# A change to a kernel

A Trainium2 kernel in raw Bass. Each change is traced through the code before it is run; then its result is given, and at the end why.

## The inputs

From the reference program:

~~~python
D_MODEL = 1024
BATCH = 1
SEQ = 256
DEPTH = 2
NSA_HEADS = 8
NSA_KV_GROUPS = 2
NSA_HPG = NSA_HEADS // NSA_KV_GROUPS
NSA_HEAD_DIM = 64
NSA_WIDTH = NSA_HEADS * NSA_HEAD_DIM
NSA_KV_WIDTH = NSA_KV_GROUPS * NSA_HEAD_DIM
NSA_N_KV = 6
CMP_BLOCK = 32
CMP_STRIDE = 16
SEL_BLOCK = 64
SEL_TOP_N = 16
WINDOW = 512
NSA_QBLOCK = 64
POOL_WINDOWS = (2, 4, 8, 16)
POOL_GROUPS = len(POOL_WINDOWS)
POOL_WIDTH = D_MODEL - NSA_WIDTH
POOL_GROUP_DIM = POOL_WIDTH // POOL_GROUPS
A_IN = NSA_WIDTH + NSA_N_KV * NSA_KV_WIDTH + 3 * NSA_HEADS + POOL_WIDTH
GLA_HEADS = 4
GLA_KEY_WIDTH = D_MODEL // 2
GLA_VAL_WIDTH = D_MODEL
GLA_DK = GLA_KEY_WIDTH // GLA_HEADS
GLA_DV = GLA_VAL_WIDTH // GLA_HEADS
GLA_GATE_RANK = 16
GLA_TAU = 16.0
GLA_CHUNK = 64
C_IN = 2 * GLA_KEY_WIDTH + 2 * GLA_VAL_WIDTH + GLA_GATE_RANK
D_FF = 4 * D_MODEL
N_EVEN = (DEPTH + 1) // 2
N_ODD = DEPTH // 2
ALPHA = (2 * DEPTH) ** 0.25
BETA = (8 * DEPTH) ** -0.25
LN_EPS = 1e-5
MASK_VALUE = -1e30
DEPTH_2 = 1
def setup_inputs(seed=0):
    out = dict(first_inputs(seed))
    for name, value in second_inputs(seed + 1).items():
        if name != "x":
            out[name + "_2"] = value
    return out
def setup_inputs(seed=0):
    import zlib
    import numpy as np
    out = dict(_drawn_inputs(seed))
    spreads = {}
    factors = {'a_cmp_pos': 8.0,
     'a_cmp_b1': 21.903,
     'c_gate_b': 5.487,
     'dn_norm_g_2': 2.846,
     'sgu_ln_g_2': 6.026,
     'sgu_ln_b_2': 37.303,
     'spatial_b_2': 2.9,
     'router_group_b_2': 6.204,
     'router_expert_b_2': 32.968,
     'ln2_b_2': 2.858}
    for name, (base, spread) in spreads.items():
        noise = np.random.default_rng([zlib.crc32(name.encode()), seed]).standard_normal(out[name].shape)
        drawn = base * np.exp(spread * noise) if base else spread * noise
        out[name] = __import__('jax').numpy.asarray(drawn.astype(out[name].dtype))
    for name, factor in factors.items():
        out[name] = (out[name] * factor).astype(out[name].dtype)
    return out
~~~

## The kernel

This version passes the check below. Parts that the changes do not touch are left out, as marked.

~~~python
from contextlib import ExitStack
import concourse.bass as bass
from concourse import mybir
ALU = mybir.AluOpType
ACT = mybir.ActivationFunctionType
AX = mybir.AxisListType
F32 = mybir.dt.float32
BF16 = mybir.dt.bfloat16
F32R = mybir.dt.float32r
P = 128
T = 256
TT = T // P
D = 1024
KT = D // P
BANK = 512
PIECE = 2048
W = 256
RING = 3
PARTS = 3
# ... lines 20 to 26 left out
NFF = 16
NEXP = 16
# ... lines 29 to 34 stand in the diff
LEVELS = 7
def build(nc, A, out):
    def bc(ap, shape):
        return ap.broadcast_to(shape)
    with ExitStack() as ctx:
        def sb(name, shape, dt=F32):
            return ctx.enter_context(nc.sbuf_tensor(name, shape, dt))
        sems = {}
        def S(name):
            if name not in sems:
                sems[name] = ctx.enter_context(nc.semaphore(name))
            return sems[name]
        PS = ctx.enter_context(nc.psum_tensor("PS", [P, 8, BANK], F32))
        ring = sb("ring", [P, RING, PIECE])
        w_hi = sb("w_hi", [P, PARTS, PIECE], F32R)
        w_lo = sb("w_lo", [P, PARTS, PIECE], F32R)
        xt = sb("xt", [P, TT, D])
        x_both = sb("x_both", [P, 2, KT, T], F32R)
        x_hi, x_lo = x_both[:, 0], x_both[:, 1]
# ... lines 54 to 57 left out
        ident = sb("ident", [P, P])
# ... lines 59 to 76 left out
        def narrow_view(t, name):
            o, n = NARROW[name]
# ... lines 79 to 85 stand in the diff
        in_group = sb("in_group", [P, TT, GROUPS], BF16)
        first = sb("first", [P, 1], mybir.dt.int32)
# ... lines 88 to 100 left out
        expert = sb("expert", [P, 13584], F32R)
# ... lines 102 to 180 left out
        s_y = carve(0, 8, T)
        u_u, u_v = carve(DB, TT, D), carve(13324, TT, D)
# ... lines 183 to 191 stand in the diff
        e_PT = expert[:, 12288:13568].rearrange("p (s n) -> p s n", s=SLOT_TILES)
        e_cl = expert[:, 13568:13584].rearrange("p (t a e) -> p t a e", t=TT, a=2)
        e_sg, e_h = carve(13584, 2, T), carve(14096, 2, T)
        e_lg = carve(14608, TT, 20)
        e_sm = carve(14656, 16, TT, 4)
        e_el = carve(14784, TT, 16)
        e_c = carve(14816, SLOT_TILES, PER_GROUP)
        e_of = carve(14836, 4, GROUPS)
        r_hi, r_lo = ((expert[:, 6144 + i * D:6144 + (i + 1) * D], o[:, KT // 2:].rearrange("p k n -> p (k n)")) for i, o in enumerate((o_hi, o_lo)))
        e_hi, e_lo = (t[:, 0:TT] for t in (o_hi, o_lo))
        def by_k(ap):
            return ap.rearrange("p (k q) -> p k q", k=KT)
        chunks = []
        def cols(pre, src, c0, n, first=0):
# ... lines 206 to 208 left out
        def paired(pre, src, c0, n, first=0):
# ... lines 210 to 212 left out
        def rowsof(pre, src, r0, n, first=0):
# ... lines 214 to 248 left out
        for hb in range(2):
# ... lines 250 to 254 left out
            else:
                paired("gs", wi, UV + 3072, 4)
                paired("uv", wi, UV + 1024 + 2 * W, 2, 6)
        paired("uv", wi, UV, 4)
# ... lines 259 to 285 stand in the diff
        split = [name for name, _ in chunks if name != "cmp_w1"]
        part = {name: m for m, name in enumerate(split)}
        first_expert = [name[0] for name, _ in chunks].index("gu")
        slots = [n % RING for n in range(first_expert)]
# ... lines 290 to 292 left out
        before = []
        for n, slot in enumerate(slots):
            before.append(held.get(slot))
            held[slot] = n
        def ring_at(n):
# ... lines 298 to 304 stand in the diff
            return t[:, n, :].rearrange("p (k n) -> p k n", k=KT)
        def rowview(t, n):
            return t[:, n, :].rearrange("p (k n) -> p k n", k=2)
        def arrived(eng, name):
            s, v = landed[name]
            eng.wait_ge(S(f"weights{s}"), v)
        use, used = {}, [0] * 8
# ... lines 312 to 315 left out
        def claim(pe, name, bank):
            n = used[bank]
            used[bank] += 1
            use[name] = bank, n
            if n:
                pe.wait_ge(S(f"evac{bank}"), n)
            return PS[:, bank, :]
        def close(ins, name, chunk=None):
            bank, n = use[name]
            ins.then_inc(S(f"full{bank}"), 1)
            pieces_for[name] = reached[0]
            filled_by[name] = len(filled)
            if chunk is not None:
                release[chunk] = f"full{bank}", n + 1
        def full(eng, name):
            bank, n = use[name]
            eng.wait_ge(S(f"full{bank}"), n + 1)
            return PS[:, bank, :]
        def evacuated(ins, name):
            ins.then_inc(S(f"evac{use[name][0]}"), 1)
        def read_out(eng, name):
            bank, n = use[name]
            eng.wait_ge(S(f"evac{bank}"), n + 1)
# ... lines 339 to 344 left out
        def _(pe):
            passed = [0]
            mm = nc.tensor.matmul
            def flat(ap):
                return ap.rearrange("p a b -> p (a b)")
            def spent(ins, chunk):
                passed[0] += 1
                ins.then_inc(S("w_spent"), 1)
                release[chunk] = "w_spent", passed[0]
            def take(chunk):
                m = part[chunk]
                reached[0] = m + 1
                pe.wait_ge(S("pieces_split"), m + 1)
                return m % PARTS
            def take_high(chunk):
                m = part[chunk]
                reached[0] = m + 1
                pe.wait_ge(S("hi_split"), m + 1)
                return m % PARTS
            def take_low(chunk):
                pe.wait_ge(S("pieces_split"), part[chunk] + 1)
            def high_products(out, w, x, token, first):
                for i in range(2):
                    a, b = (x[i], w) if token else (w, x[i])
                    mm(out, a, b, start=first and i == 0, stop=False, skip_group_check=True)
            def low_product(out, w, x, token, last):
                a, b = (x[0], w) if token else (w, x[0])
                return mm(out, a, b, start=False, stop=last, skip_group_check=True)
# ... lines 373 to 493 left out
                def rounded(t, b):
                    if (t, b) == (0, 1):
                        pe.wait_ge(S("x_hi"), l + 1)
                    else:
                        pe.wait_ge(S("x_hi_direct"), 3 * l + 2 * t + b + (t == 0))
# ... lines 499 to 581 left out
            def advance(steps, n=None):
                for i, _ in enumerate(steps):
                    if i + 1 == n:
                        return
# ... lines 586 to 724 left out
            def gathered(out, r, k, slots, first):
                for t in range(TT):
# ... lines 727 to 824 stand in the diff
                        claim(pe, ("m5", t, half), out_bank(t, half))
                    out = PS[:, out_bank(t, half), :]
                    for s in tiles:
                        read_out(pe, ("y", s, half))
                        for i, y in enumerate(e_y[s]):
# ... lines 830 to 836 stand in the diff
            for j in range(4):
# ... lines 838 to 1266 left out
            def kept_busy(n):
                for _ in range(n):
                    mm(PS[:, 5, :].rearrange("p (a b) -> p a b", a=4), identb[:], maskb[:].unsqueeze(1).broadcast_to([P, 4, P]), start=True, stop=True)
# ... lines 1270 to 1273 left out
            router_logits(1)
            kept_busy(1)
# ... lines 1276 to 1324 stand in the diff
                advance(gate_up(e, 0))
# ... lines 1326 to 1334 stand in the diff
                    last_down(t, half)
                    spread(t, (SLOT_TILES - 1,), last=True, halves=(half,))
# ... lines 1337 to 1339 left out
        def _(ve):
            v = nc.vector
            steps = [0]
            def after(ins):
                steps[0] += 1
                ins.then_inc(S("vec_step"), 1)
                ve.wait_ge(S("vec_step"), steps[0])
            pieces = [0]
            def split_ahead(n, ahead=PARTS - 1):
                while pieces[0] < min(n + ahead, len(split)):
                    m = pieces[0]
                    pieces[0] += 1
                    ve.wait_ge(S("hi_split"), m + 1)
                    v.tensor_tensor(w_lo[:, m % PARTS], ring_at(index[split[m]]), w_hi[:, m % PARTS].bitcast(F32), ALU.subtract)\
                        .then_inc(S("pieces_split"), 1)
            def bank(name, ahead=PARTS - 1):
                split_ahead(pieces_for[name], ahead)
                return full(ve, name)
# ... lines 1358 to 1360 left out
            def flat(ap):
                return ap.rearrange("p a b -> p (a b)")
# ... lines 1363 to 1443 left out
            v.memset(cst[:, 0:1], LN_EPS)
            v.memset(cst[:, 1:2], NORM_EPS)
# ... lines 1446 to 1454 stand in the diff
                v.memset(a_kk[64 * g:64 * g + 64, 1 - g], 0.0)
                v.memset(a_kc[64 * g:64 * g + 64, 1 - g], 0.0)
# ... lines 1457 to 1459 left out
            halves = [slice(h * PIECE // 2, (h + 1) * PIECE // 2) for h in range(2)]
            ve.wait_ge(S("first_weights"), 16)
            v.tensor_copy(w_hi[:, 0, halves[0]], ring[:, 0, halves[0]]).then_inc(S("first_hi"), 1)
            for h in range(2):
# ... lines 1464 to 1467 left out
                ve.wait_ge(S("hi_split" if h else "first_hi"), 1)
# ... lines 1469 to 1636 left out
                evacuated(v.tensor_copy(flat(c_S[:, 2 * j:2 * j + 2]), ps), ("gu", j))
# ... lines 1638 to 1880 left out
            def sm(i, n=4):
                return e_sm[:, i, :, 0:n]
# ... lines 1883 to 1894 left out
            grp = e_el.rearrange("p t (g j) -> p t g j", g=4)
# ... lines 1896 to 1927 stand in the diff
            v.tensor_tensor(sm(11), sm(11), one(12), ALU.mult)
            after(v.reciprocal(sm(14, 1), sm(14, 1)))
            after(v.tensor_tensor(sm(8), sm(8), sm(11), ALU.add))
# ... lines 1931 to 1979 stand in the diff
            a = nc.scalar.activation
            steps = [0]
            def after(ins):
                steps[0] += 1
                ins.then_inc(S("act_step"), 1)
                act.wait_ge(S("act_step"), steps[0])
            pieces = [0]
            def split_ahead(n, ahead=PARTS - 1):
                while pieces[0] < min(n + ahead, len(split)):
# ... lines 1989 to 1991 left out
                    if m >= PARTS:
                        sem, value = release[split[m - PARTS]]
                        act.wait_ge(S(sem), value)
                    a(w_hi[:, m % PARTS], ring_at(index[split[m]]), ACT.Copy).then_inc(S("hi_split"), 1)
            def bank(name, ahead=PARTS - 1):
                split_ahead(pieces_for[name], ahead)
                return full(act, name)
# ... lines 1999 to 2004 left out
            def flat(ap):
                return ap.rearrange("p a b -> p (a b)")
# ... lines 2007 to 2328 left out
            for j in range(4):
                ps = bank(("gT", j))
                a(flat(x_hi[:, 2 * j:2 * j + 2]), ps, ACT.Copy).then_inc(S("gated_hi"), 1)
            for j in range(4):
                ps = bank(("yT", j)).rearrange("p (k t) -> p k t", k=4)
                a(o_hi[:, 4 * (j // 2):4 * (j // 2) + 4, j % 2 * P:(j % 2 + 1) * P], ps, ACT.Copy).then_inc(S("y_hi"), 1)
# ... lines 2335 to 2337 left out
            def rounded_r(t):
                act.wait_ge(S("xt_ready"), 4 * TT + t + 1)
                a(r_hi[t], xt[:, t], ACT.Copy).then_inc(S("r_hi"), 1)
# ... lines 2341 to 2345 left out
            turned_half(0, 0)
# ... lines 2347 to 2352 stand in the diff
            n_norm[0] += 1
# ... lines 2354 to 2411 stand in the diff
            gp = nc.gpsimd
            steps = [0]
            def after(ins):
                steps[0] += 1
                ins.then_inc(S("pool_step"), 1)
                pool.wait_ge(S("pool_step"), steps[0])
# ... lines 2418 to 2420 left out
            def load_affine(n, rows=gb):
                for i in range(2):
                    gp.dma_start(rows[:, i, :], AFF[n][i].unsqueeze(0).broadcast_to([P, D])).then_inc(S("affine"), 16)
# ... lines 2424 to 2430 left out
            gp.tensor_copy(identb[:], ident[:]).then_inc(S("identity"), 1)
# ... lines 2432 to 2496 left out
            gp.dma_start(gw2[16:17, :], A["c_gate_b"]).then_inc(S("gate_w"), 16)
# ... lines 2498 to 2514 left out
            gp.dma_start(u_w, A["spatial_w_2"][0].rearrange("g t s -> t g s")).then_inc(S("sp_w"), 16)
            pool.wait_ge(S("sp_w"), 16)
            gp.affine_select(out=u_w, in_=u_w, compare_op=ALU.is_ge, fill=0.0, base=0, pattern=[[0, 8], [-1, P]],
                             channel_multiplier=1).then_inc(S("sp_w_masked"), 1)
# ... lines 2519 to 2525 stand in the diff
            for t in range(TT):
                sp.dma_start(xt[:, t], A["x"][0, t * P:(t + 1) * P, :]).then_inc(S(f"x_in{t}"), 16)
            def load_vectors():
                sp.wait_ge(S("rows_zero"), 1)
                loads = []
                def load(dst, src):
                    loads.append(sp.dma_start(dst, src).then_inc(S("vectors"), 16))
# ... lines 2533 to 2545 left out
            def load_small():
                def load(dst, src, done="small"):
                    sp.dma_start(dst, src).then_inc(S(done), 16)
# ... lines 2549 to 2558 left out
                load(brt[:, 4:20], A["router_expert_b_2"].broadcast_to([P, 16]))
# ... lines 2560 to 2567 stand in the diff
                else:
# ... lines 2569 to 2582 stand in the diff
                        sp.wait_ge(S(f"full{cmp_used[0]}"), cmp_used[1] + 1)
                if n == 0:
                    (_, src, _), = parts
                    for h, name in enumerate(("first_weights", "weights0")):
                        dst = ring[:, 0, h * PIECE // 2:(h + 1) * PIECE // 2].rearrange("p (k n) -> p k n", n=W)
# ... lines 2588 to 2594 stand in the diff
                        load_expert(what, e, k0, kn, ring_at(n), first_group)
                    continue
                for where, src, (k, c) in parts:
# ... lines 2598 to 2602 left out
                    sp.dma_start(dst, src).then_inc(S(f"weights{slots[n]}"), 16)
# ... lines 2604 to 2629 left out
~~~

## The check

Each version is built for the chip and then run in the instruction-level simulator with its race detector on. The run must end, and the outputs must be finite and agree with the reference within bounds. A version can fail by a data race, a semaphore race, a deadlock, NaN or inf, wrong values, a read of memory that it has not written, or a refusal by the build. The simulator fills memory that was never written with NaN and refuses most reads of bytes that still belong to an earlier tile.

## Change 1, to the kernel above

~~~diff
--- before.py
+++ after.py
@@ -29,6 +29,7 @@
 GROUPS = 4
 PER_GROUP = NEXP // GROUPS
 SLOT_TILES = GROUPS + 1
+STEPS = SLOT_TILES * PER_GROUP
 VECTORS = 16 * 14
 SMALL = 16 * 8
 FIRST_SMALL = 16 * 3
@@ -79,7 +80,7 @@
             return t[:, o:o + KT * n].rearrange("p (k n) -> p k n", n=n)
         slot_no = sb("slot_no", [P, SLOT_TILES * P])
         counts = sb("counts", [P, 2, GROUPS])
-        shifts = sb("shifts", [P, GROUPS, GROUPS])
+        moved_by = sb("moved_by", [P, GROUPS])
         start_of = sb("start_of", [P, GROUPS], BF16)
         trib = sb("trib", [P, P], BF16)
         onesb = sb("onesb", [P, P], BF16)
@@ -183,9 +184,10 @@
         u_w, u_wT = carve(DB + 2048, 8, P), carve(DB + 3072, 8, P)
         s_abT = carve(11276, T)
         xs_hi, xs_lo = (expert[:, o:o + KT * 3 * P].rearrange("p (k n) -> p k n", k=KT) for o in (0, 3072))
-        e_y = [(x_hi[:].rearrange("p (t h) n -> p t h n", t=TT)[:, i].rearrange("p h n -> p (h n)"),
-                x_lo[:].rearrange("p (t h) n -> p t h n", t=TT)[:, i].rearrange("p h n -> p (h n)")) for i in range(TT)]
-        e_y += [(expert[:, o:o + D], expert[:, o + D:o + 2 * D]) for o in (6144, 8192, 10240)]
+        in_x = [(x_hi[:].rearrange("p (t h) n -> p t h n", t=TT)[:, i].rearrange("p h n -> p (h n)"),
+                 x_lo[:].rearrange("p (t h) n -> p t h n", t=TT)[:, i].rearrange("p h n -> p (h n)")) for i in range(TT)]
+        in_arena = [(expert[:, o:o + D], expert[:, o + D:o + 2 * D]) for o in (6144, 8192, 10240)]
+        e_y = [in_arena[0], in_x[0], in_x[1], in_arena[1], in_arena[2]]
         e_P = expert[:, 8192:9472].rearrange("p (t n) -> p t n", t=TT)
         e_xT = carve(10240, KT, T)
         e_lT = carve(14864, P, p=20)
@@ -259,27 +261,19 @@
         paired("yd", A["w_dn_out_2"][0], 0, 4)
         paired("yg", A["w_sgu_out_2"][0], 0, 4)
         rowsof("sout", A["w_out_2"][0], 0, 4)
-        for e in range(NEXP):
+        for e in range(STEPS):
             for h in range(2):
-                ks = [(KT // 2 * h, KT // 2)] if (e, h) != (0, 0) else [(0, 2), (2, 2)]
-                chunks.append((("gu", 2 * e + h), [(what, (e, k0), (kn, W)) for k0, kn in ks for what in ("gate", "up")]))
+                chunks.append((("gu", 2 * e + h), [(what, (e, KT // 2 * h), (KT // 2, W)) for what in ("gate", "up")]))
             if e:
                 chunks.append((("ed", e - 1), [("down", (e - 1, 0), (2, D))]))
-        chunks.append((("ed", NEXP - 1), [("down", (NEXP - 1, 0), (2, D))]))
-        def place(largest, g):
-            i = (g - largest) % GROUPS
-            return i + 1 if i else 0
-        def tiles_of(e):
-            return (0, 1) if e < PER_GROUP else (e // PER_GROUP + 1,)
+        chunks.append((("ed", STEPS - 1), [("down", (STEPS - 1, 0), (2, D))]))
+        def tile_of(e):
+            return e // PER_GROUP
         def slot_x(x_, xs, s):
             return x_[:, :, s * P:(s + 1) * P] if s < TT else xs[:, :, (s - TT) * P:(s - TT + 1) * P]
-        last_of = [PER_GROUP * (i + 1) - 1 for i in range(GROUPS - 1)] + [NEXP - 2]
-        def parity(e, s):
-            return s if s < TT else e % 2
-        def h_count(e, s):
-            return sum(len(tiles_of(i)) for i in range(e)) + (s == 1) + 1
+        last_of = [PER_GROUP * (i + 1) - 1 for i in range(SLOT_TILES - 1)] + [STEPS - 2]
         def y_bank(s, half):
-            return 4 + 2 * (s if s < TT else s % 2) + half
+            return 4 + 2 * (s % 2) + half
         def out_bank(t, half):
             return ((6, 7), (0, 2))[t][half]
         index = {name: n for n, (name, _) in enumerate(chunks)}
@@ -298,7 +292,7 @@
             return ring[:, slots[n], :] if slots[n] < RING else ring_e[:, 0:PIECE]
         landed, count = {}, [0] * (RING + 1)
         for n, (name, parts) in enumerate(chunks):
-            count[slots[n]] += 32 if name == ("gu", 0) else 16 * len(parts)
+            count[slots[n]] += 16 * len(parts)
             landed[name] = slots[n], count[slots[n]]
         release = {}
         def colview(t, n):
@@ -727,98 +721,78 @@
                     ins = mm(out, r[t][:, k * P:(k + 1) * P], e_P[:, t, slots], start=first and t == 0, stop=t == TT - 1, skip_group_check=True)
                 return ins
             def gate_up(e, half):
-                if (e, half) == (0, 0):
-                    n = part[("gu", 0)] % PARTS
-                    pe.wait_ge(S("first_high"), 1)
+                s = tile_of(e)
+                n = take_high(("gu", 2 * e + half))
+                wh, wl = (w[:, n, :].rearrange("p (u k n) -> p k u n", u=2, k=KT // 2) for w in (w_hi, w_lo))
+                xh, xl = slot_x(x_hi, xs_hi, s), slot_x(x_lo, xs_lo, s)
+                ps = PS[:, use[("gu", e)][0], :] if half else claim(pe, ("gu", e), e % 2)
+                ps = ps.rearrange("p (u n) -> p u n", u=2)
+                if e == 0:
+                    for what in ("x0h", "x0l"):
+                        read_out(pe, (what, half))
+                for k in range(KT // 2):
+                    high_products(ps, wh[:, k], tuple(t[:, KT // 2 * half + k, :] for t in (xh, xl)), True, (half, k) == (0, 0))
+                yield
+                take_low(("gu", 2 * e + half))
+                for k in range(KT // 2):
+                    ins = low_product(ps, wl[:, k], (xh[:, KT // 2 * half + k, :],), True, half == 1 and k == KT // 2 - 1)
+                if half:
+                    close(ins, ("gu", e), ("gu", 2 * e + 1))
                 else:
-                    n = take_high(("gu", 2 * e + half))
-                wh, wl = (w[:, n, :].rearrange("p (u k n) -> p k u n", u=2, k=KT // 2) for w in (w_hi, w_lo))
-                tiles = tiles_of(e)
-                todo = [(low, s) for low in range(2) for s in tiles] if e == 0 else [(low, s) for s in tiles for low in range(2)]
-                for low, s in todo:
-                    if low:
-                        ps = PS[:, use[("gu", e, s)][0], :]
-                        if s == tiles[0]:
-                            take_low(("gu", 2 * e + half))
-                    else:
-                        ps = PS[:, use[("gu", e, s)][0], :] if half else claim(pe, ("gu", e, s), parity(e, s) + 2 * (e == 1))
-                    ps = ps.rearrange("p (u n) -> p u n", u=2)
-                    xh, xl = slot_x(x_hi, xs_hi, s), slot_x(x_lo, xs_lo, s)
-                    for k in range(KT // 2):
-                        x = tuple(t[:, KT // 2 * half + k, :] for t in (xh, xl))
-                        if (e, s, low) == (0, 0, 0) and k % 2 == 0:
-                            for what in ("x0h", "x0l"):
-                                read_out(pe, (what, KT // 4 * half + k // 2))
-                            if (half, k) == (0, 2):
-                                take_high(("gu", 0))
-                        if low:
-                            ins = low_product(ps, wl[:, k], x, True, half == 1 and k == KT // 2 - 1)
-                        else:
-                            high_products(ps, wh[:, k], x, True, (half, k) == (0, 0))
-                    if low and half:
-                        close(ins, ("gu", e, s), ("gu", 2 * e + 1) if s == tiles[-1] else None)
-                    elif low and s == tiles[-1]:
-                        spent(ins, ("gu", 2 * e))
-                    yield
+                    spent(ins, ("gu", 2 * e))
+                yield
             def rest_gathered(k):
                 for i, (what, r) in enumerate((("xsh", r_hi), ("xsl", r_lo))):
                     ps = claim(pe, (what, k), 4 + 2 * (k % 2) + i)
-                    close(gathered(ps[:, 0:3 * P], r, k, slice(T, SLOT_TILES * P), True), (what, k))
+                    close(gathered(ps, r, k, slice(P, SLOT_TILES * P), True), (what, k))
             def placement_turned(j):
-                ps = claim(pe, ("PT", j), j % 2)
+                ps = claim(pe, ("PT", j), 6 + j % 2)
                 for i in range(2 * j, min(2 * j + 2, SLOT_TILES)):
                     for t in range(TT):
                         o = (i - 2 * j) * T + t * P
                         ins = nc.tensor.transpose(ps[:, o:o + P], e_P[:, t, i * P:(i + 1) * P].bitcast(F32), ident[:])
                 close(ins, ("PT", j))
-            def hidden_spread(e, s):
-                read_out(pe, ("gu", e, s))
-                ps = claim(pe, ("hT", e, s), 2 + parity(e, s))
+            def hidden_spread(e):
+                read_out(pe, ("gu", e))
+                ps = claim(pe, ("hT", e), 2 + e % 2)
                 for k in range(2):
-                    ins = mm(ps[:, k * T:(k + 1) * T], e_h[:, parity(e, s), k * P:(k + 1) * P], e_PT[:, s].bitcast(F32), start=True, stop=True)
-                close(ins, ("hT", e, s))
+                    ins = mm(ps[:, k * T:(k + 1) * T], e_h[:, e % 2, k * P:(k + 1) * P], e_PT[:, tile_of(e)].bitcast(F32), start=True, stop=True)
+                close(ins, ("hT", e))
             def last_down(t, half):
-                n = take(("ed", NEXP - 1))
+                n = take(("ed", STEPS - 1))
                 wh, wl = rowview(w_hi, n), rowview(w_lo, n)
-                read_out(pe, ("hT", NEXP - 1, SLOT_TILES - 1))
+                read_out(pe, ("hT", STEPS - 1))
                 for k in range(2):
                     b, c = slice(half * BANK, (half + 1) * BANK), slice(t * P, (t + 1) * P)
                     products(PS[:, out_bank(t, half), :], e_hi[:, k, c], e_lo[:, k, c], wh[:, k, b], wl[:, k, b], False, False)
             def hidden_turned(e):
-                for s in tiles_of(e):
-                    read_out(pe, ("gu", e, s))
-                    ps = claim(pe, ("hT", e, s), parity(e, s) + 2 * (e > 0))
-                    for k in range(2):
-                        ins = nc.tensor.transpose(ps[:, k * P:(k + 1) * P], e_h[:, parity(e, s), k * P:(k + 1) * P], ident[:])
-                    close(ins, ("hT", e, s))
+                read_out(pe, ("gu", e))
+                ps = claim(pe, ("hT", e), 2 + e % 2)
+                for k in range(2):
+                    ins = nc.tensor.transpose(ps[:, k * P:(k + 1) * P], e_h[:, e % 2, k * P:(k + 1) * P], ident[:])
+                close(ins, ("hT", e))
             def expert_down(e):
                 n = take_high(("ed", e))
                 wh, wl = rowview(w_hi, n), rowview(w_lo, n)
-                i, j = e // PER_GROUP, e % PER_GROUP
-                for s in tiles_of(e):
-                    read_out(pe, ("hT", e, s))
-                    c = slice(parity(e, s) * P, parity(e, s) * P + P)
-                    def part_of(low, half):
+                s, c = tile_of(e), slice(e % 2 * P, e % 2 * P + P)
+                read_out(pe, ("hT", e))
+                for low in range(2):
+                    if low:
+                        take_low(("ed", e))
+                    for half in range(2):
+                        if not low and e % PER_GROUP == 0:
+                            claim(pe, ("y", s, half), y_bank(s, half))
                         b, out = slice(half * BANK, (half + 1) * BANK), PS[:, y_bank(s, half), :]
                         for k in range(2):
                             h_hi, h_lo = e_hi[:, k, c], e_lo[:, k, c]
                             if low:
                                 ins = low_product(out, wl[:, k, b], (h_hi,), True, e in last_of and k == 1)
                             else:
-                                high_products(out, wh[:, k, b], (h_hi, h_lo), True, j == 0 and k == 0)
+                                high_products(out, wh[:, k, b], (h_hi, h_lo), True, e % PER_GROUP == 0 and k == 0)
                         if low and e in last_of:
-                            close(ins, ("y", s, half), ("ed", e) if half and s else None)
-                        elif (low, half) == (1, 1) and s:
+                            close(ins, ("y", s, half), ("ed", e) if half else None)
+                        elif low and half:
                             spent(ins, ("ed", e))
-                    for half in range(2):
-                        if j == 0:
-                            claim(pe, ("y", s, half), y_bank(s, half))
-                    for half in range(2):
-                        part_of(0, half)
-                    if s in (0, i + 1):
-                        take_low(("ed", e))
-                    for half in range(2):
-                        part_of(1, half)
             def spread(t, tiles, first=False, last=False, halves=(0, 1)):
                 for half in halves:
                     if first:
@@ -830,7 +804,7 @@
                             ins = mm(out, e_PT[:, s, t * P:(t + 1) * P], y[:, half * BANK:(half + 1) * BANK],
                                      start=first and (s, i) == (tiles[0], 0), stop=last and (s, i) == (tiles[-1], 1), skip_group_check=True)
                     if last:
-                        close(ins, ("m5", t, half), ("ed", NEXP - 1) if (t, half) == (1, 1) else None)
+                        close(ins, ("m5", t, half), ("ed", STEPS - 1) if (t, half) == (1, 1) else None)
             def x_ready(l):
                 pe.wait_ge(S("x_split"), 4 * (l + 2))
             pe.wait_ge(S("identity"), 1)
@@ -1276,49 +1250,60 @@
             logits_by_token(1)
             kept_busy(4)
             ps = claim(pe, "rank", 4)
-            mm(ps[:, 0:12].rearrange("p (a g) -> p a g", a=3)[:, 0:2], onesb[:], start_of[:].unsqueeze(1).broadcast_to([P, TT, GROUPS]),
-               start=True, stop=False, skip_group_check=True)
+            by_tile = ps[:, 0:4 * GROUPS].rearrange("p (a t g) -> p t a g", a=2, t=TT)
+            def counted(o, where, t, stop):
+                return mm(o, where[:], in_group[:, t].unsqueeze(1).broadcast_to([P, o.shape[1], GROUPS]), start=False, stop=stop, skip_group_check=True)
+            everyone = ps[:, 4 * GROUPS:5 * GROUPS].unsqueeze(1)
+            mm(by_tile[:, :, 1], onesb[:], start_of[:].unsqueeze(1).broadcast_to([P, TT, GROUPS]), start=True, stop=False, skip_group_check=True)
             pe.wait_ge(S("routed"), 1)
-            mm(ps[:, 0:4], trib[:], in_group[:, 0], start=False, stop=True, skip_group_check=True)
-            for o in (4, 8):
-                mm(ps[:, o:o + 4], onesb[:], in_group[:, 0], start=False, stop=False, skip_group_check=True)
+            counted(by_tile[:, 0], trib, 0, True)
+            counted(by_tile[:, 1], onesb, 0, False)
+            counted(everyone, onesb, 0, False)
             pe.wait_ge(S("routed"), 2)
-            for o, last in ((4, trib), (8, onesb)):
-                ins = mm(ps[:, o:o + 4], last[:], in_group[:, 1], start=False, stop=True, skip_group_check=True)
-            close(ins, "rank")
-            kept_busy(9)
+            counted(by_tile[:, 1], trib, 1, True)
+            close(counted(everyone, onesb, 1, True), "rank")
+            kept_busy(6)
             pe.wait_ge(S("placed"), 1)
             pe.wait_ge(S("r_hi"), TT)
-            for j in range(4):
-                for what, r, banks in (("x0h", r_hi, (6, 7, 2, 3)), ("x0l", r_lo, (4, 0, 1, 4))):
+            for j in range(2):
+                for i, (what, r) in enumerate((("x0h", r_hi), ("x0l", r_lo))):
                     if r is r_lo:
                         pe.wait_ge(S("r_split"), TT)
-                    ps = claim(pe, (what, j), banks[j])
-                    for k in (2 * j, 2 * j + 1):
-                        ins = gathered(ps[:, (k - 2 * j) * T:(k - 2 * j + 1) * T], r, k, slice(0, T), k == 2 * j)
+                    ps = claim(pe, (what, j), (6, 2)[i] + j)
+                    for k in range(4):
+                        ins = gathered(ps[:, k * P:(k + 1) * P], r, 4 * j + k, slice(0, P), k == 0)
                     close(ins, (what, j))
-            for half in range(2):
-                advance(gate_up(0, half))
             def combination_by_slot():
                 pe.wait_ge(S("combined"), 1)
-                ps = claim(pe, "ct", 6)
+                ps = claim(pe, "ct", 3)
                 for s in range(SLOT_TILES):
                     for t in range(TT):
                         ins = mm(ps[:, 8 * s:8 * s + 8], e_P[:, t, s * P:(s + 1) * P],
                                  e_cl[:, t].rearrange("p a e -> p (a e)"), start=(s, t) == (0, 0), stop=t == TT - 1, skip_group_check=True)
                 close(ins, "ct")
-            combination_by_slot()
+            halves = [gate_up(0, 0), gate_up(0, 1)]
+            for _ in range(2):
+                for g in halves:
+                    next(g)
             pe.wait_ge(S("placed"), 2)
+            rest_gathered(0)
+            rest_gathered(1)
             for half in range(2):
-                for i, _ in enumerate(gate_up(1, half)):
-                    rest_gathered(KT // 2 * half + i)
-                if half == 0:
-                    hidden_turned(0)
+                steps = gate_up(1, half)
+                next(steps)
+                rest_gathered(2 + 2 * half)
+                if half:
+                    combination_by_slot()
+                next(steps)
+                rest_gathered(3 + 2 * half)
+            hidden_turned(0)
+            rest_gathered(6)
+            rest_gathered(7)
             placement_turned(0)
             placement_turned(1)
             expert_down(0)
             placement_turned(2)
-            for e in range(2, NEXP):
+            for e in range(2, STEPS):
                 if e == PER_GROUP:
                     for what in ("xsh", "xsl"):
                         read_out(pe, (what, KT - 1))
@@ -1326,9 +1311,9 @@
                 hidden_turned(e - 1)
                 advance(gate_up(e, 1))
                 expert_down(e - 1)
-                if e == NEXP - 3:
+                if e == STEPS - 3:
                     spread(0, range(SLOT_TILES - 1), first=True)
-            hidden_spread(NEXP - 1, SLOT_TILES - 1)
+            hidden_spread(STEPS - 1)
             spread(1, range(SLOT_TILES - 1), first=True, halves=(0,))
             for t in range(TT):
                 for half in range(2):
@@ -1446,9 +1431,8 @@
             for i in range(GROUPS):
                 v.memset(counts[:, 0, i:i + 1], float(GROUPS - i))
                 v.memset(counts[:, 1, i:i + 1], float(i))
-                v.memset(start_of[:, i:i + 1], float(place(0, i)))
-                for g in range(GROUPS):
-                    v.memset(shifts[:, i, g:g + 1], float(P * (place(i, g) - place(0, g))))
+                v.memset(start_of[:, i:i + 1], float(i))
+                v.memset(moved_by[:, i:i + 1], float(P * (GROUPS - 1 - i)))
             v.memset(a_g1v, 0.0)
             v.memset(a_pc, 0.0)
             for g in range(2):
@@ -1896,32 +1880,42 @@
             after(v.tensor_tensor(grp, el, sm(2).unsqueeze(3).broadcast_to([P, TT, 4, 4]), ALU.mult))
             v.tensor_reduce(sm(5), e_el.rearrange("p t (g j) -> p t j g", g=4), AX.X, ALU.add)
             ps = full(ve, "rank")
-            largest, moved, shift = e_of[:, 0], e_el.rearrange("p t c -> p (t c)")[:, 0:16].rearrange("p (c g) -> p c g", c=GROUPS), e_of[:, 1]
-            after(v.scalar_tensor_tensor(largest, ps[:, 8:12], float(P) + 0.5, counts[:, 1], ALU.is_gt, ALU.mult))
-            v.tensor_reduce(first[:], largest, AX.X, ALU.max).then_inc(S("first_known"), 1)
-            after(v.scalar_tensor_tensor(moved, ps[:, 8:12].unsqueeze(2).broadcast_to([P, GROUPS, GROUPS]), float(P) + 0.5, shifts[:], ALU.is_gt, ALU.mult))
-            after(v.tensor_reduce(shift, moved.rearrange("p c g -> p g c"), AX.X, ALU.add))
-            evacuated(v.tensor_tensor(sm(1), ps[:, 0:8].rearrange("p (t g) -> p t g", t=TT), e_of[:, 1:2].broadcast_to([P, TT, 4]), ALU.add), "rank")
-            read_out(ve, "rank")
+            rank, slot = (ps[:, o:o + TT * GROUPS].rearrange("p (t g) -> p t g", t=TT) for o in (0, TT * GROUPS))
+            after(v.scalar_tensor_tensor(sm(1), rank, float(P) + 0.5, moved_by[:].unsqueeze(1).broadcast_to([P, TT, GROUPS]), ALU.is_gt, ALU.mult))
+            after(v.tensor_tensor(sm(1), slot, sm(1), ALU.add))
             after(v.tensor_tensor(sm(1), sm(1), sm(2), ALU.mult))
             after(v.tensor_reduce(sm(4, 1), sm(1), AX.X, ALU.add))
             def placed(slots):
                 for t in range(TT):
                     ins = v.tensor_scalar(e_P[:, t, slots], slot_no[:, slots], sm(4)[:, t, 0:1], None, ALU.is_equal)
                 ins.then_inc(S("placed"), 1)
-            placed(slice(0, T))
+            placed(slice(0, P))
             low_rows(1)
-            placed(slice(T, SLOT_TILES * P))
-            for j in range(4):
-                evacuated(v.tensor_copy(flat(x_lo[:, 2 * j:2 * j + 2]), full(ve, ("x0l", j))), ("x0l", j))
-            split_ahead(part[("gu", 0)] + 1, 0)
+            largest = e_of[:, 0]
+            evacuated(v.scalar_tensor_tensor(largest, ps[:, 4 * GROUPS:5 * GROUPS], float(P) + 0.5, counts[:, 1], ALU.is_gt, ALU.mult), "rank")
+            read_out(ve, "rank")
+            v.tensor_reduce(first[:], largest, AX.X, ALU.max).then_inc(S("first_known"), 1)
+            placed(slice(P, SLOT_TILES * P))
+            for j in range(2):
+                evacuated(v.tensor_copy(x_lo[:, 4 * j:4 * j + 4, 0:P], full(ve, ("x0l", j)).rearrange("p (k n) -> p k n", k=4)), ("x0l", j))
+            def rest_low(k):
+                ps = full(ve, ("xsl", k))
+                v.tensor_copy(x_lo[:, k, P:T], ps[:, 0:P])
+                evacuated(v.tensor_copy(xs_lo[:, k], ps[:, P:]), ("xsl", k))
+            def low_halves(name):
+                split_ahead(part[name] + 1, 0)
+            low_halves(("gu", 0))
+            low_halves(("gu", 1))
+            rest_low(0)
             after(v.tensor_reduce(sm(6, 1), sm(5), AX.X, ALU.max))
             after(first_of(sm(5), 7, 6, sm(8)))
             after(v.scalar_tensor_tensor(sm(9), sm(8), NEG, sm(5), ALU.mult, ALU.add))
             after(v.tensor_reduce(sm(10, 1), sm(9), AX.X, ALU.max))
             v.tensor_tensor(sm(12, 1), sm(10, 1), sm(6, 1), ALU.subtract).then_inc(S("router_arg"), 1)
             after(first_of(sm(9), 7, 10, sm(11)))
-            split_ahead(part[("gu", 1)] + 1, 0)
+            low_halves(("gu", 2))
+            rest_low(1)
+            rest_low(2)
             ve.wait_ge(S("router_exp"), 2)
             after(v.tensor_reduce(sm(14, 1), sm(3), AX.X, ALU.add))
             after(v.scalar_tensor_tensor(sm(14, 1), sm(12, 1), 1.0, sm(14, 1), ALU.add, ALU.mult))
@@ -1931,49 +1925,47 @@
             after(v.tensor_tensor(sm(8), sm(8), one(14), ALU.mult))
             after(v.tensor_copy(e_cl[:, :, 0], sm(8)))
             v.tensor_tensor(e_cl[:, :, 1], sm(8), e_cl[:, :, 0].bitcast(F32), ALU.subtract).then_inc(S("combined"), 1)
-            split_ahead(part[("gu", 2)] + 1, 0)
+            rest_low(3)
             ps = full(ve, "ct")[:, 0:8 * SLOT_TILES].rearrange("p (s a e) -> p s a e", s=SLOT_TILES, a=2)
             after(v.tensor_copy(e_c, ps[:, :, 0]))
             evacuated(v.tensor_tensor(e_c, e_c, ps[:, :, 1], ALU.add), "ct")
             read_out(ve, "ct")
             def hidden(e):
-                for s in tiles_of(e):
-                    ps = bank(("gu", e, s), PARTS - 1 if e else 1)
-                    ve.wait_ge(S("expert_silu"), h_count(e, s))
-                    evacuated(v.scalar_tensor_tensor(e_h[:, parity(e, s)], ps[:, W:], e_c[:, s, e % PER_GROUP:e % PER_GROUP + 1],
-                                                     e_sg[:, parity(e, s)], ALU.mult, ALU.mult), ("gu", e, s))
+                ps = bank(("gu", e), PARTS - 1 if e > 1 else 0)
+                ve.wait_ge(S("expert_silu"), e + 1)
+                evacuated(v.scalar_tensor_tensor(e_h[:, e % 2], ps[:, W:], e_c[:, tile_of(e), e % PER_GROUP:e % PER_GROUP + 1],
+                                                 e_sg[:, e % 2], ALU.mult, ALU.mult), ("gu", e))
             def hidden_low(e):
-                for s in tiles_of(e):
-                    ps = bank(("hT", e, s))[:, 0:T].rearrange("p (k n) -> p k n", k=2)
-                    ve.wait_ge(S("expert_hi"), h_count(e, s))
-                    c = slice(parity(e, s) * P, parity(e, s) * P + P)
-                    evacuated(v.tensor_tensor(e_lo[:, :, c], ps, e_hi[:, :, c].bitcast(F32), ALU.subtract), ("hT", e, s))
-            def rows_low(e):
-                for s in tiles_of(e):
-                    for half in range(2):
-                        b = slice(half * BANK, (half + 1) * BANK)
-                        ps = bank(("y", s, half))
-                        ve.wait_ge(S("expert_rows"), 2 * s + half + 1)
-                        evacuated(v.tensor_tensor(e_y[s][1][:, b], ps, e_y[s][0][:, b].bitcast(F32), ALU.subtract), ("y", s, half))
-            def rest_low(ks):
-                for k in ks:
-                    evacuated(v.tensor_copy(xs_lo[:, k], bank(("xsl", k), 1)[:, 0:3 * P]), ("xsl", k))
+                ps = bank(("hT", e), PARTS - 1 if e > 1 else 0)[:, 0:T].rearrange("p (k n) -> p k n", k=2)
+                ve.wait_ge(S("expert_hi"), e + 1)
+                c = slice(e % 2 * P, e % 2 * P + P)
+                evacuated(v.tensor_tensor(e_lo[:, :, c], ps, e_hi[:, :, c].bitcast(F32), ALU.subtract), ("hT", e))
+            def rows_low(s):
+                for half in range(2):
+                    b = slice(half * BANK, (half + 1) * BANK)
+                    ps = bank(("y", s, half))
+                    ve.wait_ge(S("expert_rows"), 2 * s + half + 1)
+                    evacuated(v.tensor_tensor(e_y[s][1][:, b], ps, e_y[s][0][:, b].bitcast(F32), ALU.subtract), ("y", s, half))
             def spread_low(e):
-                ps = bank(("hT", e, SLOT_TILES - 1)).rearrange("p (k n) -> p k n", k=2)
-                ve.wait_ge(S("expert_hi"), h_count(e, SLOT_TILES - 1))
-                evacuated(v.tensor_tensor(e_lo, ps, e_hi.bitcast(F32), ALU.subtract), ("hT", e, SLOT_TILES - 1))
+                ps = bank(("hT", e)).rearrange("p (k n) -> p k n", k=2)
+                ve.wait_ge(S("expert_hi"), e + 1)
+                evacuated(v.tensor_tensor(e_lo, ps, e_hi.bitcast(F32), ALU.subtract), ("hT", e))
             hidden(0)
-            rest_low(range(KT // 2))
+            low_halves(("gu", 3))
+            rest_low(4)
+            rest_low(5)
             hidden_low(0)
-            rest_low(range(KT // 2, KT))
+            rest_low(6)
+            rest_low(7)
+            low_halves(("ed", 0))
             hidden(1)
-            for e in range(2, NEXP):
+            for e in range(2, STEPS):
                 hidden_low(e - 1)
                 hidden(e)
                 if e % PER_GROUP == 0:
-                    rows_low(e - 1)
-            spread_low(NEXP - 1)
-            rows_low(NEXP - 2)
+                    rows_low(e // PER_GROUP - 1)
+            spread_low(STEPS - 1)
+            rows_low(SLOT_TILES - 1)
             last_norm(5, ALPHA2)
         @block.scalar
         def _(act):
@@ -2347,6 +2339,7 @@
             turned_half(0, 1)
             rounded_r(0)
             logits_out(0)
+            split_ahead(part[("gu", 0)] + 1, 0)
             full(act, ("m4", 1, 1))
             turned_half(1, 0)
             deviation(1)
@@ -2354,58 +2347,58 @@
             turned_half(1, 1)
             logits_out(1)
             rounded_r(1)
-            for j in range(4):
-                evacuated(a(flat(x_hi[:, 2 * j:2 * j + 2]), full(act, ("x0h", j)), ACT.Copy), ("x0h", j))
-            m = part[("gu", 0)]
-            sem, value = landed[("gu", 0)]
-            w_first, r_first = (w.rearrange("p (u k n) -> p u k n", u=2, n=W) for w in (w_hi[:, m % PARTS], ring_at(index[("gu", 0)])))
-            for h in range(2):
-                act.wait_ge(S(f"weights{sem}" if h else "first_quarters"), value if h else 32)
-                a(w_first[:, :, 2 * h:2 * h + 2], r_first[:, :, 2 * h:2 * h + 2], ACT.Copy).then_inc(S("hi_split" if h else "first_high"), 1)
-            pieces[0] += 1
+            split_ahead(part[("gu", 1)] + 1, 0)
+            for j in range(2):
+                evacuated(a(x_hi[:, 4 * j:4 * j + 4, 0:P], full(act, ("x0h", j)).rearrange("p (k n) -> p k n", k=4), ACT.Copy), ("x0h", j))
+            def rest_high(k):
+                ps = full(act, ("xsh", k))
+                a(x_hi[:, k, P:T], ps[:, 0:P], ACT.Copy)
+                evacuated(a(xs_hi[:, k], ps[:, P:], ACT.Copy), ("xsh", k))
+            def rounded(name):
+                split_ahead(part[name] + 1, 0)
+            def gate(e):
+                ps = bank(("gu", e), PARTS - 1 if e > 1 else 0)
+                a(e_sg[:, e % 2], ps[:, 0:W], ACT.Silu).then_inc(S("expert_silu"), 1)
+            def hidden_high(e):
+                ps = bank(("hT", e), PARTS - 1 if e > 1 else 0)[:, 0:T].rearrange("p (k n) -> p k n", k=2)
+                a(e_hi[:, :, e % 2 * P:e % 2 * P + P], ps, ACT.Copy).then_inc(S("expert_hi"), 1)
+            def rows_high(s):
+                for half in range(2):
+                    ps = bank(("y", s, half))
+                    a(e_y[s][0][:, half * BANK:(half + 1) * BANK], ps, ACT.Copy).then_inc(S("expert_rows"), 1)
+            def placement_out(j):
+                ps = full(act, ("PT", j))
+                n = min(2, SLOT_TILES - 2 * j)
+                evacuated(a(flat(e_PT[:, 2 * j:2 * j + n]), ps[:, 0:n * T], ACT.Copy), ("PT", j))
+            rounded(("gu", 2))
             act.wait_ge(S("router_arg"), 1)
             a(e_sm[:, 3], e_sm[:, 3], ACT.Exp).then_inc(S("router_exp"), 1)
-            split_ahead(part[("gu", 1)] + 1, 0)
+            rest_high(0)
             act.wait_ge(S("router_arg"), 2)
             a(e_sm[:, 12, :, 0:1], e_sm[:, 12, :, 0:1], ACT.Exp).then_inc(S("router_exp"), 1)
+            rest_high(1)
+            rest_high(2)
+            rounded(("gu", 3))
             a(cst[:, 3:4], cst[:, 0:1], ACT.Silu)
-            split_ahead(part[("gu", 2)] + 1, 0)
-            def gate(e):
-                for s in tiles_of(e):
-                    ps = bank(("gu", e, s))
-                    a(e_sg[:, parity(e, s)], ps[:, 0:W], ACT.Silu).then_inc(S("expert_silu"), 1)
-            def hidden_high(e):
-                for s in tiles_of(e):
-                    ps = bank(("hT", e, s))[:, 0:T].rearrange("p (k n) -> p k n", k=2)
-                    c = slice(parity(e, s) * P, parity(e, s) * P + P)
-                    a(e_hi[:, :, c], ps, ACT.Copy).then_inc(S("expert_hi"), 1)
-            def rows_high(e):
-                for s in tiles_of(e):
-                    for half in range(2):
-                        ps = bank(("y", s, half))
-                        a(e_y[s][0][:, half * BANK:(half + 1) * BANK], ps, ACT.Copy).then_inc(S("expert_rows"), 1)
-            def rest_high(ks):
-                for k in ks:
-                    evacuated(a(xs_hi[:, k], bank(("xsh", k), 1)[:, 0:3 * P], ACT.Copy), ("xsh", k))
-            def placement_out(j):
-                ps = bank(("PT", j))
-                n = min(2, SLOT_TILES - 2 * j)
-                evacuated(a(flat(e_PT[:, 2 * j:2 * j + n]), ps[:, 0:n * T], ACT.Copy), ("PT", j))
             gate(0)
-            rest_high(range(KT // 2))
+            rest_high(3)
+            rounded(("ed", 0))
+            rest_high(4)
+            rest_high(5)
             hidden_high(0)
-            rest_high(range(KT // 2, KT))
+            rest_high(6)
+            rest_high(7)
             gate(1)
             for j in range(3):
                 placement_out(j)
-            for e in range(2, NEXP):
+            for e in range(2, STEPS):
                 hidden_high(e - 1)
                 gate(e)
                 if e % PER_GROUP == 0:
-                    rows_high(e - 1)
-            ps = bank(("hT", NEXP - 1, SLOT_TILES - 1)).rearrange("p (k n) -> p k n", k=2)
+                    rows_high(e // PER_GROUP - 1)
+            ps = bank(("hT", STEPS - 1)).rearrange("p (k n) -> p k n", k=2)
             a(e_hi, ps, ACT.Copy).then_inc(S("expert_hi"), 1)
-            rows_high(NEXP - 2)
+            rows_high(SLOT_TILES - 1)
             layer_norm(5, last=True)
         @block.gpsimd
         def _(pool):
@@ -2519,7 +2512,7 @@
             read_out(pool, ("yd", 3))
             load_affine(5)
             pool.wait_ge(S("xt_ready"), 5 * TT)
-            read_out(pool, ("gu", 1, 1))
+            read_out(pool, ("gu", 1))
             load_affine(6)
         @block.sync
         def _(sp):
@@ -2560,8 +2553,8 @@
                 load(adt[:, 0], A["a_log_2"].broadcast_to([P, 8]))
                 load(adt[:, 1], A["dt_bias_2"].broadcast_to([P, 8]))
             def load_expert(what, e, k0, kn, ring_part, first_group):
-                group = (first_group + e // PER_GROUP) % GROUPS
-                src = A[f"expert_w_{what}_2"][0][bass.ds(group * PER_GROUP + e % PER_GROUP, 1)]
+                n_ = e if e < NEXP else first_group * PER_GROUP + e % PER_GROUP
+                src = A[f"expert_w_{what}_2"][0][n_:n_ + 1] if e < NEXP else A[f"expert_w_{what}_2"][0][bass.ds(n_, 1)]
                 if what == "down":
                     sp.dma_start(ring_part.rearrange("p (k n) -> p k n", k=2), src.rearrange("e (k p) n -> p (e k) n", p=P))\
                         .then_inc(S(f"weights{slots[n]}"), 16)
@@ -2569,14 +2562,14 @@
                     o = PIECE // 2 * (what == "up")
                     sp.dma_start(ring_part[:, o:o + PIECE // 2].rearrange("p (k n) -> p k n", n=W)[:, k0 % (KT // 2):k0 % (KT // 2) + kn, :],
                                  src.rearrange("e (k p) n -> p (e k) n", p=P)[:, k0:k0 + kn, :])\
-                        .then_inc(S("first_quarters" if (e, k0, kn) == (0, 0, 2) else f"weights{slots[n]}"), 16)
+                        .then_inc(S(f"weights{slots[n]}"), 16)
             first_group = None
             small = load_small()
             for n, (name, parts) in enumerate(chunks):
                 if n == RING:
                     load_vectors()
                 if n >= RING:
-                    name_before = chunks[n - RING if before[n] is None else before[n]][0]
+                    name_before = chunks[before[n]][0] if before[n] is not None else ("sout", 0) if n > first_expert else chunks[n - RING][0]
                     if name_before in part:
                         sp.wait_ge(S("pieces_split"), part[name_before] + 1)
                     else:
@@ -2588,7 +2581,7 @@
                         sp.dma_start(dst, src[:, h * KT // 2:(h + 1) * KT // 2, :]).then_inc(S(name), 16)
                     continue
                 if name[0] in ("gu", "ed"):
-                    if first_group is None:
+                    if first_group is None and parts[0][1][0] == NEXP:
                         sp.wait_ge(S("first_known"), 1)
                         first_group = sp.value_load(first[0:1, 0:1], min_val=0, max_val=GROUPS - 1)
                     for what, (e, k0), (kn, _) in parts:
~~~

### Trace

1. Hunks in order.
- `STEPS` = 5*4 = 20. `shifts` is replaced by `moved_by` [P,4] fp32.
- `e_y` is reordered: tile 0 in the arena at 6144, tiles 1 and 2 in `x_hi`/`x_lo`, tiles 3 and 4 at 8192 and 10240.
- Chunks: 20 steps; `gu` 0 has two parts instead of four; `tile_of(e)` = e//4; `last_of` = [3,7,11,15,18]; `y_bank` = 4+2*(s%2)+half; landing counts follow.
- PE: `gate_up`, `hidden_turned`, `expert_down` handle one tile per step; `rest_gathered` and `placement_turned` (banks 6, 7) are changed too.
- PE: the rank matmuls have a new layout, `x0h`/`x0l` use banks 6, 7 / 2, 3, `ct` uses bank 3, and the prologue order changes.
- Vector memsets; vector routing, evacuation and split order; scalar order.
- Pool waits for `("gu", 1)`. Sync computes expert numbers, loads `first_group` later, and changes one ring wait.

2. Rank layout. `by_tile` puts rank in columns 0-7, slot in 8-15; `everyone` is 16-19. The start matmul writes 8-15 with `start=True`, so by the Trainium skill's PSUM page the bank's bits clear and only those columns are set. `counted(by_tile[:, 0], trib, 0, True)` hits columns 0-3 (bit clear, overwrite) and 8-11 (accumulate on 128g). `onesb` for t=1 hits 4-7 and 12-15, and 16-19 are overwritten first. Then tile 1 adds. Every column is written before it is added to, so no stale partial enters.

3. Is the overflow slot right? `moved_by` is 128*(3-g), applied where rank > 128.5. With inclusive rank 129 in group g the slot is 128g+129+128(3-g) = 513, the first slot of tile 4 in one-based numbering; rank 128 stays at 128g+128. This requires `trib` inclusive and `slot_no` one-based, and those lines are left out. The threshold on counts, 128.5, was already there and agrees. With 256 tokens two groups cannot both exceed 128, so tile 4 serves one group at most. With no overflow `first` is 0 and tile 4's columns of `e_P` are zero, giving zero rows.

4. Vector chain. `sm(1)` is written, waited on through `after`, added to `slot`, waited on, multiplied, reduced. `largest` carries the evacuation of bank 4, and `read_out(ve, "rank")` precedes the reduce into `first`, so its same-engine read has a semaphore. One PSUM operand per instruction holds: `moved_by`, `counts` and `sm(1)` are SBUF.

5. Gather of tile 0. Each `x0` bank takes 4*128 = 512 columns, with start only at k=0, t=0; the other three column ranges find clear bits. The copies write `x_hi[:, 4j:4j+4, 0:P]`. `gate_up(0, half)` waits `read_out` of both names at j = half, which covers k = 4*half..4*half+3. Do the rest copies collide? `rest_high` writes columns P:T of `x_hi`, while steps 0 to 3 read columns 0:P: disjoint. Tile 1 is first read at e=4, behind `read_out` of `xsh` 7 and `xsl` 7; earlier k were copied before on the same in-order engines.

6. PSUM prologue. `rest_gathered` alternates 4,5 and 6,7; it writes 4*128 = 512 columns from `slice(P, 640)`. k=0 claims bank 4 after `rank`, k=1 banks 6, 7 after `x0h`, k=2 after k=0's evacuations. `ct` takes 3 after `x0l` 1, `hT` 0 takes 2 after `x0l` 0, `hT` 1 takes 3 after `ct`. `PT` 0 and 1 take 6 and 7 after k=7. Tile 0's y takes 4, 5 after k=6. Every claim waits `evac`, so no bank is shared unordered.

7. Can the prologue deadlock? Pieces from `gu` 0: gu0, gu1, gu2, gu3, ed0, gu4, gu5, ed1, gu6.
- gu3 needs gu0's `spent`; ed0 needs `full` of `gu` 0. Scalar issues gu3 after `rest_high(2)`, which PE reaches after gate_up(1,0)'s high part, needing gu2, already rounded.
- Vector gives gu0 and gu1 low halves before `rest_low(0)`, and gu2 before `rest_low(1)`. `router_arg` 2 comes after `rest_low(0)`; scalar's exponential follows `rest_high(0)`.
- `combined` precedes `rest_low(3)`; PE's `ct` follows `rest_gathered(4)`, which needs only k=2's copies. gu3's low half follows `hidden(0)`, needing `gate(0)`, which scalar runs once `gu` 0 closes.
No cycle appears.

8. Handover to the loop. `hidden_high(1)` has ahead 0 and `pieces_for` covering gu4, released by gu2's `spent`. `gate(2)` splits gu5, ed1, gu6; gu6 waits for gu4's `spent`, which needs gu4's low half, done by vector in `hidden_low(1)` before its bank wait. PE then has gu5 for gate_up(2,1). `placement_out(2)` precedes this on scalar and needs `expert_down(0)`, whose ed0 halves are both issued earlier. It proceeds.

9. Parity reuse at a middle step, e=9. `e_sg[1]` is rewritten after `full` of `gu` 9, whose claim of bank 1 waits for `hidden(7)`. `e_h[1]` is rewritten after gate_up(9,1), later on PE than hidden_turned(7). `e_hi` columns 128:256 wait for `hT` 9, issued after expert_down(7). All closed.

10. Overlays. Tile 0's rows overwrite `r_hi[0]` and `r_lo[0]` (6144:8192) after y 0 closes, later on PE than every gather. Tile 1's rows overwrite k 0-3 of `x_hi`/`x_lo` after expert_down(7), past gate_up(7). Tile 3's rows at 8192 cover `e_P`, whose last reader is `placement_turned(2)`. Tile 4 ends at 12288, where `e_PT` starts.

11. Tail. y 3 closes in iteration 16; `spread(0, range(4))` at e=17 waits its `evac` and claims 6, 7, while tile 4 holds 4, 5. y 4 closes in expert_down(18), iteration 19. `hidden_spread(19)` takes bank 3; the full `e_hi` write follows its close, hence after expert_down(18). `spread(1, ...)` claims bank 0 after `gu` 18.

12. Sync queue. `gu` 0 has two parts, both on the slot's semaphore, 32 counts, matching `16 * len(parts)`; `first_quarters` has no reader left. For e in 16..19 the register gives first_group*4 + e%4, at most 15, read after `first_known`; tile 4's weights are those of the overflowing group.

13. The relaxed ring wait: `("sout", 0) if n > first_expert`. It applies only where a slot has no earlier holder, which is `ring_e`'s first use. Is `ring_e` still read then? Its allocation and the slot lines (290-292) are left out, so this stays open. The sync queue's earlier waits in program order also hold. Likewise `split_ahead(part[("gu", 0)] + 1, 0)` moves ahead of `full(act, ("m4", 1, 1))`; its release is an earlier `sout` piece, and nothing printed makes PE need a later scalar instruction to reach it.

14. Weighing. The printed lines show bits, claims, evacuations and piece order consistent. The riskiest new access is the copy into `x_hi[:, k, P:T]` beside tile 0's reads, closed by disjoint columns and the `xsh`/`xsl` 7 `read_out` at e == 4. The residual risk is the first load into `ring_e`, which would show as a data race. A pass is the forecast.

Verdict before the run: it passes the check (chance of passing: 70 in 100).

### Result

The version deadlocked.

~~~text
DeadlockException: Deadlock detected!
simulate(): machine quiescent with 29 timeline(s) still parked — deadlock:
  core 0 I-10149: parked on SemWait { wait: SyncWait { sync_type: semaphore, id: 104, ant_name: Some("full1"), wait_mode: sem_ge_imm, wait_value: Some(9), wait_reg: None }, receive_overhead_ns: 8 }
  core 0 I-11471: parked on SemWait { wait: SyncWait { sync_type: semaphore, id: 139, ant_name: Some("hidden"), wait_mode: sem_ge_imm, wait_value: Some(18), wait_reg: None }, receive_overhead_ns: 8 }
  core 0 I-11732: parked on SemWait { wait: SyncWait { sync_type: semaphore, id: 115, ant_name: Some("pieces_split"), wait_mode: sem_ge_imm, wait_value: Some(57), wait_reg: None }, receive_overhead_ns: 0 }
[cut]
~~~

## Trying a fix

The message parks one queue on `full1` at 9, one on `hidden` at 18 and one on `pieces_split` at 57. Two 32-piece feed-forward layers and the second block precede the experts, so 57 likely lies near the earlier gated layer. There a kept vector line evacuates `("gu", j)`. Change 1 renames expert banks from `("gu", e, s)` to `("gu", e)`. `claim` and `close` store `use` and `pieces_for` by name while the tensor queue is built, before the others. The expert entries therefore replace the earlier ones: the vector queue evacuates the wrong bank, and any `full` or `bank` on that name demands a future count or future pieces. Expert bank names must be distinct on every engine. `("hT", e)` lost its third element too, so it is renamed likewise; chunk names stay, being kept in other tables.

~~~diff
--- before.py
+++ after.py
@@ -726,5 +726,5 @@
                 wh, wl = (w[:, n, :].rearrange("p (u k n) -> p k u n", u=2, k=KT // 2) for w in (w_hi, w_lo))
                 xh, xl = slot_x(x_hi, xs_hi, s), slot_x(x_lo, xs_lo, s)
-                ps = PS[:, use[("gu", e)][0], :] if half else claim(pe, ("gu", e), e % 2)
+                ps = PS[:, use[("egu", e)][0], :] if half else claim(pe, ("egu", e), e % 2)
                 ps = ps.rearrange("p (u n) -> p u n", u=2)
                 if e == 0:
@@ -738,5 +738,5 @@
                     ins = low_product(ps, wl[:, k], (xh[:, KT // 2 * half + k, :],), True, half == 1 and k == KT // 2 - 1)
                 if half:
-                    close(ins, ("gu", e), ("gu", 2 * e + 1))
+                    close(ins, ("egu", e), ("gu", 2 * e + 1))
                 else:
                     spent(ins, ("gu", 2 * e))
@@ -754,27 +754,27 @@
                 close(ins, ("PT", j))
             def hidden_spread(e):
-                read_out(pe, ("gu", e))
-                ps = claim(pe, ("hT", e), 2 + e % 2)
+                read_out(pe, ("egu", e))
+                ps = claim(pe, ("ehT", e), 2 + e % 2)
                 for k in range(2):
                     ins = mm(ps[:, k * T:(k + 1) * T], e_h[:, e % 2, k * P:(k + 1) * P], e_PT[:, tile_of(e)].bitcast(F32), start=True, stop=True)
-                close(ins, ("hT", e))
+                close(ins, ("ehT", e))
             def last_down(t, half):
                 n = take(("ed", STEPS - 1))
                 wh, wl = rowview(w_hi, n), rowview(w_lo, n)
-                read_out(pe, ("hT", STEPS - 1))
+                read_out(pe, ("ehT", STEPS - 1))
                 for k in range(2):
                     b, c = slice(half * BANK, (half + 1) * BANK), slice(t * P, (t + 1) * P)
                     products(PS[:, out_bank(t, half), :], e_hi[:, k, c], e_lo[:, k, c], wh[:, k, b], wl[:, k, b], False, False)
             def hidden_turned(e):
-                read_out(pe, ("gu", e))
-                ps = claim(pe, ("hT", e), 2 + e % 2)
+                read_out(pe, ("egu", e))
+                ps = claim(pe, ("ehT", e), 2 + e % 2)
                 for k in range(2):
                     ins = nc.tensor.transpose(ps[:, k * P:(k + 1) * P], e_h[:, e % 2, k * P:(k + 1) * P], ident[:])
-                close(ins, ("hT", e))
+                close(ins, ("ehT", e))
             def expert_down(e):
                 n = take_high(("ed", e))
                 wh, wl = rowview(w_hi, n), rowview(w_lo, n)
                 s, c = tile_of(e), slice(e % 2 * P, e % 2 * P + P)
-                read_out(pe, ("hT", e))
+                read_out(pe, ("ehT", e))
                 for low in range(2):
                     if low:
@@ -1932,13 +1932,13 @@
             read_out(ve, "ct")
             def hidden(e):
-                ps = bank(("gu", e), PARTS - 1 if e > 1 else 0)
+                ps = bank(("egu", e), PARTS - 1 if e > 1 else 0)
                 ve.wait_ge(S("expert_silu"), e + 1)
                 evacuated(v.scalar_tensor_tensor(e_h[:, e % 2], ps[:, W:], e_c[:, tile_of(e), e % PER_GROUP:e % PER_GROUP + 1],
-                                                 e_sg[:, e % 2], ALU.mult, ALU.mult), ("gu", e))
+                                                 e_sg[:, e % 2], ALU.mult, ALU.mult), ("egu", e))
             def hidden_low(e):
-                ps = bank(("hT", e), PARTS - 1 if e > 1 else 0)[:, 0:T].rearrange("p (k n) -> p k n", k=2)
+                ps = bank(("ehT", e), PARTS - 1 if e > 1 else 0)[:, 0:T].rearrange("p (k n) -> p k n", k=2)
                 ve.wait_ge(S("expert_hi"), e + 1)
                 c = slice(e % 2 * P, e % 2 * P + P)
-                evacuated(v.tensor_tensor(e_lo[:, :, c], ps, e_hi[:, :, c].bitcast(F32), ALU.subtract), ("hT", e))
+                evacuated(v.tensor_tensor(e_lo[:, :, c], ps, e_hi[:, :, c].bitcast(F32), ALU.subtract), ("ehT", e))
             def rows_low(s):
                 for half in range(2):
@@ -1948,7 +1948,7 @@
                     evacuated(v.tensor_tensor(e_y[s][1][:, b], ps, e_y[s][0][:, b].bitcast(F32), ALU.subtract), ("y", s, half))
             def spread_low(e):
-                ps = bank(("hT", e)).rearrange("p (k n) -> p k n", k=2)
+                ps = bank(("ehT", e)).rearrange("p (k n) -> p k n", k=2)
                 ve.wait_ge(S("expert_hi"), e + 1)
-                evacuated(v.tensor_tensor(e_lo, ps, e_hi.bitcast(F32), ALU.subtract), ("hT", e))
+                evacuated(v.tensor_tensor(e_lo, ps, e_hi.bitcast(F32), ALU.subtract), ("ehT", e))
             hidden(0)
             low_halves(("gu", 3))
@@ -2358,8 +2358,8 @@
                 split_ahead(part[name] + 1, 0)
             def gate(e):
-                ps = bank(("gu", e), PARTS - 1 if e > 1 else 0)
+                ps = bank(("egu", e), PARTS - 1 if e > 1 else 0)
                 a(e_sg[:, e % 2], ps[:, 0:W], ACT.Silu).then_inc(S("expert_silu"), 1)
             def hidden_high(e):
-                ps = bank(("hT", e), PARTS - 1 if e > 1 else 0)[:, 0:T].rearrange("p (k n) -> p k n", k=2)
+                ps = bank(("ehT", e), PARTS - 1 if e > 1 else 0)[:, 0:T].rearrange("p (k n) -> p k n", k=2)
                 a(e_hi[:, :, e % 2 * P:e % 2 * P + P], ps, ACT.Copy).then_inc(S("expert_hi"), 1)
             def rows_high(s):
@@ -2397,5 +2397,5 @@
                 if e % PER_GROUP == 0:
                     rows_high(e // PER_GROUP - 1)
-            ps = bank(("hT", STEPS - 1)).rearrange("p (k n) -> p k n", k=2)
+            ps = bank(("ehT", STEPS - 1)).rearrange("p (k n) -> p k n", k=2)
             a(e_hi, ps, ACT.Copy).then_inc(S("expert_hi"), 1)
             rows_high(SLOT_TILES - 1)
@@ -2513,5 +2513,5 @@
             load_affine(5)
             pool.wait_ge(S("xt_ready"), 5 * TT)
-            read_out(pool, ("gu", 1))
+            read_out(pool, ("egu", 1))
             load_affine(6)
         @block.sync
~~~

The earlier `("gu", j)` keeps its own bank, count and piece number, so the gated layer waits for events before it again. The expert claims, closes, waits and evacuations use `egu` and `ehT` throughout, with no count moved. No space or semaphore is added. The risk is a second fault that the early stop hid: the expert prologue has never run, and the first load into `ring_e` rests on left-out lines. A pass is more likely than not. Chance of passing: 71 in 100.

The patched version passed the check.

The pass bears out the name clash and shows no second fault in the simulator; the patched version was not run on a chip. The patch cures the fault, adds no wait and gives up nothing of the change. The `egu` and `ehT` renames were tested only together, so the need for `ehT` is not proven. That two 32-piece layers place 57 near the gated layer was a guess at left-out lines. The claim of the earlier `("gu", j)` and the wait before its copy are left out as well, so that the copy evacuated the wrong bank, rather than the same bank under a later count, is inferred, and none of the three parked waits was traced to its line.

## Why change 1 failed

The deciding rule is one name per fill: `use[name] = bank, n` keeps only the last claim of a name, and queues emitted after the tensor queue read that last value. The rule comes from the kernel's own code. Before the change the tile `s`, as third member of the expert key, kept it apart from the two-part key on the `c_S` copy.

A chip would hang too: the waits are in the program, and the Trainium skill's page on debugging hangs lists unsatisfiable semaphore waits as a cause. Not run there.

The trace in hindsight. No step visited the names. Step 1 listed `("gu", 1)` without asking who else used that key, and step 6 held that "Every claim waits `evac`" while reading `use` as if each name had one claim. Step 7 closed with "No cycle appears" after checking only the expert pieces, the router waits and `ct`, so its search covered only the new prologue. Steps 8 and 9 rested on the same assumption.

The printed code was enough: the `c_S` copy and the removed lines with the three-part key both stand in it.

Step 13 left the first load into `ring_e` open, and step 14 named it as the residual risk. The patched version keeps that line in `name_before`, and no race was reported for it. Step 14's claim that the printed lines show claims and evacuations consistent does not hold: the key on the `c_S` copy clashes with the new claims.

To carry over. When a change shortens or renames a key of a build-time table such as `use`, search the whole kernel for another claim or reader with the same resulting key, because engines emitted later see only the last value.
